# A change to a kernel

A Trainium2 kernel in Tile. Each change is traced through the code before it is run; then its result is given, and at the end why.

## The inputs

From the reference program:

~~~python
D_MODEL = 1024
BATCH = 1
SEQ = 512
DEPTH = 1
HEAD_DIM = 64
DILATED_GROUPS = ((128, 1), (512, 4), (2048, 16))
N_DIL = len(DILATED_GROUPS)
HEADS_PER_GROUP = 8
N_ATTN_HEADS = N_DIL * HEADS_PER_GROUP
ATTN_WIDTH = N_ATTN_HEADS * HEAD_DIM
ATTN_OUT_WIDTH = HEADS_PER_GROUP * HEAD_DIM
ATTN_BLOCK = 128
N_REL_BUCKETS = 32
REL_MAX_DISTANCE = 2048
D_INNER = 2 * D_MODEL
SSM_HEAD_DIM = 64
N_SSM_HEADS = D_INNER // SSM_HEAD_DIM
N_SSM_GROUPS = 4
HEADS_PER_SSM_GROUP = N_SSM_HEADS // N_SSM_GROUPS
D_STATE = 128
CONV_WIDTH = 4
SSD_CHUNK = 128
XBC_WIDTH = D_INNER + 2 * N_SSM_GROUPS * D_STATE
N_BRANCHES = 2
D_FF = -(-8 * D_MODEL // (3 * 256)) * 256
IN_PROJ_WIDTH = 3 * ATTN_WIDTH + D_INNER + XBC_WIDTH + N_SSM_HEADS + N_BRANCHES * D_MODEL
EPS = 1e-6
kernel_name = "hybrid_dilated_attn_ssd_gated_block"
_drawn_inputs = setup_inputs
def setup_inputs(seed: int = 0) -> dict:
    key = jax.random.key(seed)
    ks = jax.random.split(key, 20)
    f32 = jnp.float32
    nrm = lambda k, shape, scale: jax.random.normal(k, shape, f32) * scale
    dt0 = jnp.exp(jax.random.uniform(ks[5], (DEPTH, N_SSM_HEADS), f32, math.log(1e-3), math.log(1e-1)))
    return {
        "x": nrm(ks[0], (BATCH, SEQ, D_MODEL), 1.0),
        "norm1_w": 1.0 + nrm(ks[1], (DEPTH, D_MODEL), 0.02),
        "w_in": nrm(ks[2], (DEPTH, D_MODEL, IN_PROJ_WIDTH), D_MODEL ** -0.5),
        "conv_w": nrm(ks[3], (DEPTH, CONV_WIDTH, XBC_WIDTH), CONV_WIDTH ** -0.5),
        "conv_b": nrm(ks[4], (DEPTH, XBC_WIDTH), 0.02),
        "dt_bias": dt0 + jnp.log(-jnp.expm1(-dt0)),
        "a_log": jnp.log(jax.random.uniform(ks[6], (DEPTH, N_SSM_HEADS), f32, 1.0, 16.0)),
        "d_skip": 1.0 + nrm(ks[7], (DEPTH, N_SSM_HEADS), 0.1),
        "ssm_norm_w": 1.0 + nrm(ks[8], (DEPTH, D_INNER), 0.02),
        "w_attn_branch": nrm(ks[9], (DEPTH, ATTN_OUT_WIDTH, D_MODEL), ATTN_OUT_WIDTH ** -0.5),
        "w_ssm_branch": nrm(ks[10], (DEPTH, D_INNER, D_MODEL), D_INNER ** -0.5),
        "w_out": nrm(ks[11], (DEPTH, D_MODEL, D_MODEL), D_MODEL ** -0.5),
        "norm2_w": 1.0 + nrm(ks[12], (DEPTH, D_MODEL), 0.02),
        "w_ffn_in": nrm(ks[13], (DEPTH, D_MODEL, 2 * D_FF), D_MODEL ** -0.5),
        "w_ffn_out": nrm(ks[14], (DEPTH, D_FF, D_MODEL), D_FF ** -0.5),
        "rel_bias": nrm(ks[15], (N_REL_BUCKETS, N_ATTN_HEADS), 0.5),
        "final_norm_w": 1.0 + nrm(ks[16], (D_MODEL,), 0.02),
    }
def setup_inputs(seed=0):
    import zlib
    import numpy as np
    out = dict(_drawn_inputs(seed))
    spreads = {}
    factors = {'norm1_w': 3.174,
     'conv_b': 3.836,
     'ssm_norm_w': 5.367,
     'norm2_w': 4.333,
     'final_norm_w': 23.35,
     'd_skip': 41.698}
    for name, (base, spread) in spreads.items():
        noise = np.random.default_rng([zlib.crc32(name.encode()), seed]).standard_normal(out[name].shape)
        drawn = base * np.exp(spread * noise) if base else spread * noise
        out[name] = __import__('jax').numpy.asarray(drawn.astype(out[name].dtype))
    for name, factor in factors.items():
        out[name] = (out[name] * factor).astype(out[name].dtype)
    return out
~~~

## The kernel

This version passes the check below. Parts that the changes do not touch are left out, as marked.

~~~python
from contextlib import ExitStack
import numpy as np
import concourse.bass as bass
import concourse.tile as tile
from concourse import mybir
from concourse._compat import with_exitstack
F32 = mybir.dt.float32
F32R = mybir.dt.float32r
AF = mybir.ActivationFunctionType
ALU = mybir.AluOpType
P = 128
S = 512
D = 1024
KD = D // P
NCH = S // P
HEADS = 8
NSH = 32
NG = 4
DFF = 2816
NF = DFF // P
EPS = 1e-6
NEG = -1e30
WARM = 6
Q0, K0, Z0, X0, B0, C0, G0 = 0, 12, 24, 40, 56, 60, 64
LREL = (383, 255, 255)
OREL = (0, 383, 638)
NREL = 893
_c = 0
PRM = {}
# ... lines 30 to 32 left out
NPRM = _c
class Weights:
    def __init__(self, nc, pool, chunks, dma_ahead=2, split_ahead=1):
        self.nc, self.pool, self.chunks = nc, pool, chunks
        self.da, self.sa = dma_ahead, split_ahead
        self.i = self.loaded = self.split = 0
        self.raw, self.parts = {}, {}
    def pieces(self, i, kt):
        return [slice(k, k + 1) for k in range(kt)] if i == 0 else [slice(0, kt)]
    def load(self, ahead=None, between=None):
        while self.loaded < min(len(self.chunks), self.i + (self.da if ahead is None else ahead) + 1):
            i = self.loaded
            src = self.chunks[i]
            kt, n = src.shape[1:]
            t = self.pool.tile([P, KD * P], F32, tag="wraw", name=f"wraw{i}")[:, : kt * n]
            v = t.rearrange("p (k n) -> p k n", n=n)
            for ks in self.pieces(i, kt):
                self.nc.sync.dma_start(v[:, ks, :], src[:, ks, :])
                if between:
                    between.pop(0)()
            self.raw[i] = t
            self.loaded += 1
    def fill(self, ahead=None):
        self.load(ahead)
        while self.split < min(len(self.chunks), self.i + (self.sa if ahead is None else ahead) + 1):
            i = self.split
            kt, n = self.chunks[i].shape[1:]
            r = self.raw.pop(i)
            hi = self.pool.tile([P, KD * P], F32R, tag="whi", name=f"whi{i}")[:, : kt * n]
            lo = self.pool.tile([P, KD * P], F32R, tag="wlo", name=f"wlo{i}")[:, : kt * n]
            for ks in self.pieces(i, kt):
                cs = slice(ks.start * n, ks.stop * n)
                self.nc.scalar.activation(hi[:, cs], r[:, cs], AF.Copy)
                self.nc.vector.tensor_sub(lo[:, cs], r[:, cs], hi[:, cs])
            self.parts[i] = tuple(t.rearrange("p (k n) -> p k n", n=n) for t in (hi, lo)) + (kt,)
            self.split += 1
    def next(self):
        self.fill()
        p = self.parts.pop(self.i)
        self.i += 1
        return p
@with_exitstack
def trunk(ctx: ExitStack, tc: tile.TileContext, xT, w_in, w_v, w_dt, w_attn, w_ssm, w_out, w_fi, w_fo,
          prm_d, relb_d, ident_d, tri_d, sid_d, oneh_d, outT, dbg=None):
    nc = tc.nc
    ev, act, gp, pe = nc.vector, nc.scalar, nc.gpsimd, nc.tensor
    def dump(name, t):
        if dbg and name in dbg:
            nc.gpsimd.dma_start(dbg[name], t)
    def mm(out, lhsT, rhs, start=True, stop=True):
        pe.matmul(out, lhsT, rhs, start=start, stop=stop, skip_group_check=True)
    cst = ctx.enter_context(tc.tile_pool(name="cst", bufs=1))
    wp = ctx.enter_context(tc.tile_pool(name="wp", bufs=3))
    psp = ctx.enter_context(tc.tile_pool(name="psp", bufs=5, space=bass.MemoryType.PSUM))
    drm = ctx.enter_context(tc.tile_pool(name="drm", bufs=1, space=bass.MemoryType.DRAM))
    cnt = [0]
    def bank(tag="aux"):
        cnt[0] += 1
        return psp.tile([P, S], F32, tag=tag, name=f"{tag}{cnt[0]}", bufs=4)
    prm = cst.tile([P, NPRM], F32, name="prm")
    ident = cst.tile([P, P], F32, name="ident")
    tri = cst.tile([P, P], F32, name="tri")
    ones = cst.tile([P, P], F32, name="ones")
    mhalf = cst.tile([P, NCH], F32, name="mhalf")
    relb = cst.tile([33, 24], F32, name="relb")
    def par(name, i=0, w=1):
        a = PRM[name][0]
        return prm[:, a + i : a + i + w]
    wst = Weights(nc, wp, _chunk_plan(w_in, w_v, w_attn, w_ssm, w_out, w_fi, w_fo))
    late, quick, slow = [], [], []
    def advance(work):
        while work:
            try:
                next(work[0])
                return
            except StopIteration:
                work.pop(0)
    def hook(end):
        now = late[:]
        del late[:]
        for f in now:
            f()
        for work in list(quick):
            advance(work)
        if end:
            advance(slow)
    def drain():
        while late or any(quick) or slow:
            hook(True)
    def project(ps, rhs, first=True, last=True, at=None):
        h, l, kt = wst.next()
        for k in range(kt):
            xh, xl = rhs[k]
            mm(ps, h[:, k, :], xh, start=first and k == 0, stop=False)
            mm(ps, h[:, k, :], xl, start=False, stop=False)
            mm(ps, l[:, k, :], xh, start=False, stop=last and k == kt - 1)
            if at is not None:
                if k in at:
                    at[k]()
            elif k == 3 and kt == KD:
                hook(False)
        if at is None:
            hook(True)
        return ps
    def split(pool, src, tag, i, tags=None):
        hi = pool.tile([P, S], F32R, tag=f"{tag}h{i}", name=f"{tag}h{i}_{cnt[0]}")
        lo = pool.tile([P, S], F32R, tag=f"{tag}l{i}", name=f"{tag}l{i}_{cnt[0]}")
        act.activation(hi, src, AF.Copy)
        ev.tensor_sub(lo, src, hi)
        return hi, lo
    def square_sums(ps, sq, first, last):
        for tt in range(sq.shape[1] // P):
            mm(ps[:, tt * 64 : tt * 64 + 64], sq[:, tt * P : tt * P + P], ones[:, :64], start=first and tt == 0, stop=last)
    def inv_root(pool, ps, nt, n, eps, tag):
        cnt[0] += 1
        v = pool.tile([P, NCH], F32, tag=f"{tag}v", name=f"{tag}v{cnt[0]}")[:, :nt]
        ev.tensor_scalar(v, ps[:, 0 : nt * 64 : 64], 1.0 / n, eps, op0=ALU.mult, op1=ALU.add)
        r = pool.tile([P, NCH], F32, tag=f"{tag}r", name=f"{tag}r{cnt[0]}")[:, :nt]
        gp.tensor_tensor(r, v, mhalf[:, :nt], ALU.pow)
        return r
    def mean_pow(pool, parts, n, eps, tag):
        ps = bank()
        for i, sq in enumerate(parts):
            square_sums(ps, sq, i == 0, i == len(parts) - 1)
        return inv_root(pool, ps, parts[0].shape[1] // P, n, eps, tag)
    def spread(r):
        pb = bank()
        for tt in range(r.shape[1]):
            mm(pb[:, tt * P : tt * P + P], r[:, tt : tt + 1].to_broadcast([P, P]), ident, start=(tt == 0))
        return pb
    def perm(t):
        return t.rearrange("p (i r) -> p r i", r=4)
    def values(ps, g, c, rows, at=None):
        h, l, kt = wst.next()
        for tt in range(NCH):
            for k in range(kt):
                xh, xl = [perm(x)[:, tt, :] if g else x[:, tt * P : tt * P + P] for x in rows[c * kt + k]]
                mm(ps[tt], xh, h[:, k, :], start=(c == 0 and k == 0), stop=False)
                mm(ps[tt], xh, l[:, k, :], start=False, stop=False)
                mm(ps[tt], xl, h[:, k, :], start=False, stop=(c == 3 and k == kt - 1))
            if at is not None:
                if (c, tt) in at:
                    at[c, tt]()
            elif tt % 2:
                hook(tt == 3)
    hcw = cst.tile([P, 96], F32, name="hcw")
    hcb = cst.tile([P, 24], F32, name="hcb")
    dt, la, te, eE = [cst.tile([P, P], F32, name=n) for n in ("dt", "la", "te", "eE")]
    relw = [drm.tile([HEADS, P, LREL[g]], F32, name=f"relw{g}") for g in range(3)]
    la_d = drm.tile([NSH, S], F32, name="la_d")
    v_d = drm.tile([P, NCH, S], F32, name="v_d")
    xn_cm = tc.tile_pool(name="xn", bufs=1, reuse_waits="tile", side="right")
    xnp = xn_cm.__enter__()
    order = tc.manual_schedule(engines={mybir.EngineType.PE, mybir.EngineType.DVE, mybir.EngineType.Activation})
    order.__enter__()
    with tc.tile_pool(name="s0", bufs=1, reuse_waits="tile") as s0:
        xt = [s0.tile([P, S], F32, name=f"x{k}") for k in range(KD)]
        xu = [tuple(s0.tile([P, S], F32R, name=f"xu{n}{k}") for n in "hl") for k in range(KD)]
        v0 = s0.tile([P, NCH, S], F32, name="v0")
        rv = s0.tile([HEADS, NREL], F32, name="rv")
        laf = s0.tile([32, S], F32, name="laf")
        t128 = s0.tile([P, S], F32, name="t128")
        ssum = s0.tile([P, S], F32, name="ssum")
        col = s0.tile([P, 32], F32, name="col")
        v, ab, e, ri, ss, s2, h, dta = [s0.tile([P, P], F32, name=f"c{i}") for i in range(8)]
        wd = s0.tile([P, KD, 32], F32, name="wd")
        sid = s0.tile([P, 64], F32, name="sid")
        oneh = s0.tile([33, NREL], F32, name="oneh")
        rb1 = s0.tile([P, S], F32, name="rb1")
        def load_x(k):
            nc.sync.dma_start(xt[k], xT[k * P : (k + 1) * P, :])
        nc.scalar.dma_start(prm, prm_d)
        wst.load(0, [lambda: load_x(0), lambda: load_x(1)])
        for k in (2, 3):
            load_x(k)
        wst.load(1)
        for k in range(4, KD):
            load_x(k)
        nc.sync.dma_start(wd, w_dt)
        wst.load()
        for t, src in ((ident, ident_d), (sid, sid_d), (relb[:32, :], relb_d), (oneh, oneh_d), (tri, tri_d)):
            nc.gpsimd.dma_start(t, src)
        ev.memset(ones, 1.0)
        ev.memset(mhalf, -0.5)
        ev.memset(col, 0.0)
        ev.memset(col[:, 0:1], 1.0)
        ev.memset(relb[32:33, :], 1.0)
        act.activation(v[:, :NCH], mhalf, AF.Exp)
        pv = [bank("mm") for _ in range(NCH)]
        pq, pd = bank(), bank()
        for i in range(WARM):
            mm(pd[:, :P], ones, ones)
        wst.fill(0)
        sqs = []
        for k in range(KD):
            hi, lo = xu[k]
            act.activation(hi, xt[k], AF.Copy, scale=par("n1", k))
            ev.scalar_tensor_tensor(lo, xt[k], par("n1", k), hi.bitcast(F32), op0=ALU.mult, op1=ALU.subtract)
            q = s0.tile([P, S], F32, name=f"sq1_{k}")
            if k % 2:
                act.activation(q, xt[k], AF.Square)
            else:
                gp.tensor_mul(q, xt[k], xt[k])
            sqs.append(q)
            if k == 2:
                wst.fill(1)
        ev.tensor_scalar(hcw, par("cw", 0, 96), 0.5, None, op0=ALU.mult)
        ev.tensor_scalar(hcb, par("cb", 0, 24), 0.5, None, op0=ALU.mult)
        ev.tensor_mul(wd, wd, par("n1", 0, KD).unsqueeze(2).to_broadcast([P, KD, 32]))
        ch = lambda t: t.rearrange("p (c h) -> p c h", h=32)
        r1 = []
        def rel_rows(g):
            o, n = OREL[g], LREL[g]
            ps = bank()
            mm(ps[:HEADS, :n], relb[:, g * HEADS : (g + 1) * HEADS], oneh[:, o : o + n])
            act.activation(rv[:, o : o + n], ps[:HEADS, :n], AF.Copy)
            nc.sync.dma_start(relw[g], rv[:, o : o + n].unsqueeze(1).to_broadcast([HEADS, P, n]))
        def column_sums():
            for k in range(KD):
                r = slice(32 * (k % 4), 32 * (k % 4) + 32)
                mm(pq[r, :], col, sqs[k], start=(k < 4), stop=(k >= 4))
            act.activation(ssum, pq, AF.Copy)
        def steps():
            for k in range(KD):
                r = slice(32 * (k % 4), 32 * (k % 4) + 32)
                mm(pd[r, :], wd[:, k, :], xt[k], start=(k < 4), stop=(k >= 4))
            act.activation(t128, pd, AF.Copy)
        def first_root():
            ps = bank()
            square_sums(ps, ssum, True, True)
            r1.append(inv_root(s0, ps, NCH, D, EPS, "n1"))
        def steps_by_token():
            pt = bank()
            for c in range(NCH):
                mm(pt[:, c * 64 : c * 64 + 64], t128[:, c * P : c * P + P], sid, start=(c == 0))
            for c in range(NCH):
                ev.scalar_tensor_tensor(v[:, c * 32 : c * 32 + 32], pt[:, c * 64 : c * 64 + 32], r1[0][:, c : c + 1],
                                        par("dtb", 0, 32), op0=ALU.mult, op1=ALU.add)
        def softplus():
            ev.scalar_tensor_tensor(ab, v, -1.0, v, op0=ALU.mult, op1=ALU.max)
            act.activation(e, ab, AF.Exp, scale=-1.0)
            ev.tensor_scalar(v, v, 0.0, None, op0=ALU.max)
            ev.tensor_scalar(ri, e, 2.0, None, op0=ALU.add)
            ev.reciprocal(ri, ri)
            ev.tensor_mul(ss, e, ri)
            ev.tensor_mul(s2, ss, ss)
            ev.tensor_scalar(h, s2, 1.0 / 15, None, op0=ALU.mult)
            for c in (13, 11, 9, 7, 5, 3):
                ev.scalar_tensor_tensor(h, h, 1.0 / c, s2, op0=ALU.add, op1=ALU.mult)
            ev.scalar_tensor_tensor(h, h, 1.0, ss, op0=ALU.add, op1=ALU.mult)
            ev.scalar_tensor_tensor(dt, h, 2.0, v, op0=ALU.mult, op1=ALU.add)
            ax = s0.tile([P, 32], F32, name="ax")
            act.activation(ax, par("alog", 0, 32), AF.Exp)
            ev.scalar_tensor_tensor(ch(dta), ch(dt), -1.0, ax.unsqueeze(1).to_broadcast([P, NCH, 32]), op0=ALU.mult, op1=ALU.mult)
        xn = []
        xm, todo = {}, []
        def normalised(ks):
            for k in ks:
                xm[k] = s0.tile([P, S], F32, tag="xm", name=f"xm{k}", bufs=3)
                ev.scalar_tensor_tensor(xm[k], xt[k], par("n1", k), rb1, op0=ALU.mult, op1=ALU.mult)
                hi = xnp.tile([P, S], F32R, name=f"xnh{k}")
                lo = xnp.tile([P, S], F32R, name=f"xnl{k}")
                xn.append((hi, lo))
                act.activation(hi, xm[k], AF.Copy)
                todo.append(k)
                if len(todo) > 1 or k == KD - 1:
                    for _ in range(len(todo) if k == KD - 1 else 1):
                        i = todo.pop(0)
                        (gp if i % 2 else ev).tensor_sub(xn[i][1], xm[i], xn[i][0])
        def first_rows():
            act.activation(rb1, spread(r1[0]), AF.Copy)
        def keep(tt):
            act.activation(v0[:, tt, :], pv[tt], AF.Copy, scale=r1[0][:, tt : tt + 1])
        def decays():
            pl = bank()
            mm(pl[:, :P], tri, dta)
            mm(pl[:, P : 2 * P], ones, dta, start=False)
            act.activation(la, pl[:, :P], AF.Copy)
            act.activation(eE, pl[:, P : 2 * P], AF.Exp)
            ev.tensor_sub(te, pl[:, P : 2 * P], la)
            act.activation(te, te, AF.Exp)
        def decay_rows():
            pf = bank()
            for c in range(NCH):
                pe.transpose(pf[:32, c * P : c * P + P], la[:, c * 32 : c * 32 + 32], ident)
            act.activation(laf, pf[:32, :], AF.Copy)
            gp.dma_start(la_d, laf)
            dump("dt", dt)
            dump("la", laf)
        at = {(1, 3): column_sums, (2, 0): steps, (2, 1): first_root, (2, 3): steps_by_token, (3, 0): first_rows}
        at[3, 0] = lambda: (first_rows(), normalised(range(0, 2)), keep(0))
        at[3, 1] = lambda: (normalised(range(2, 4)), keep(1))
        at[3, 2] = lambda: (normalised(range(4, 6)), keep(2))
        at[3, 3] = lambda: (normalised(range(6, 8)), keep(3), nc.sync.dma_start(v_d, v0))
        for c in range(NCH):
            values(pv, 0, c, xu, at)
        softplus()
        pb0 = project(bank("mm"), xn, at={1: lambda: rel_rows(0), 3: lambda: rel_rows(1), 6: lambda: rel_rows(2)})
        pc0 = project(bank("mm"), xn, at={1: decays, 6: decay_rows})
    order.__exit__(None, None, None)
    sbr_cm = tc.tile_pool(name="sbr", bufs=1, reuse_waits="tile")
    sbrp = sbr_cm.__enter__()
    holder = {}
    sbr = [None] * KD
    ssm = [None] * 16
    def conv_silu(pool, ps, t, tag, bufs):
        acc = pool.tile([P, S], F32, tag="acc", name=f"acc{t}", bufs=2)
        w = lambda i: par("cw", t * 4 + i)
        act.activation(acc, ps, AF.Identity, bias=hcb[:, t : t + 1], scale=hcw[:, t * 4 + 3 : t * 4 + 4])
        for d in range(1, 4):
            ev.scalar_tensor_tensor(acc[:, d:], ps[:, : S - d], hcw[:, t * 4 + 3 - d : t * 4 + 4 - d], acc[:, d:],
                                    op0=ALU.mult, op1=ALU.add)
        th = pool.tile([P, S], F32, tag="th", name=f"th{t}", bufs=2)
        act.activation(th, acc, AF.Tanh)
        out = pool.tile([P, S], F32, tag=tag, name=f"{tag}_{t}", bufs=bufs)
        ev.scalar_tensor_tensor(out, th, 1.0, acc, op0=ALU.add, op1=ALU.mult)
        return out
    with tc.tile_pool(name="sp", bufs=1, reuse_waits="tile") as sp:
        yg = {}
        zs, xf, xm = {}, {}, {}
        def rows(t):
            lab = sp.tile([P, 2, S], F32, tag="lab", name=f"lab{t}", bufs=2)
            nc.sync.dma_start(lab, la_d[2 * t : 2 * t + 2, :].partition_broadcast(P))
            return lab
        def pair(t, g, Bt, Cf, cbm, lab):
            h0 = 2 * t
            x_tm = xm.pop(t)
            xw = sp.tile([P, 3, 2, 64], F32, tag="xw", name=f"xw{t}", bufs=2)
            de = te.rearrange("p (c h) -> p c h", h=32)[:, 0:3, h0 : h0 + 2]
            ev.tensor_mul(xw, x_tm[:, 0:3, :].rearrange("p c (e d) -> p c e d", e=2), de.unsqueeze(3).to_broadcast([P, 3, 2, 64]))
            a = sp.tile([P, 2, S], F32, tag="a", name=f"a{t}", bufs=2)
            for e in range(2):
# ... lines 365 to 368 left out
            act.activation(a, a, AF.Exp)
            ev.tensor_mul(a, a, cbm.rearrange("p c n -> p (c n)").unsqueeze(1).to_broadcast([P, 2, S]))
            ce = sp.tile([P, 2, S - P], F32, tag="ce", name=f"ce{t}", bufs=2)
            act.activation(ce, lab[:, :, P:], AF.Exp)
            gp.tensor_mul(ce, ce, Cf[:, P:].unsqueeze(1).to_broadcast([P, 2, S - P]))
            yield
            pst = bank()
            for c in range(3):
                mm(pst[:, c * P : c * P + P], Bt[:, c, :], xw[:, c].rearrange("p e d -> p (e d)"), start=(c == 0))
            Sx = sp.tile([P, 3, P], F32, tag="S", name=f"S{t}", bufs=2)
            act.activation(Sx[:, 0, :], pst[:, :P], AF.Copy)
            for c in (1, 2):
                for e in range(2):
                    i = c * 32 + h0 + e
                    ev.scalar_tensor_tensor(Sx[:, c, e * 64 : e * 64 + 64], Sx[:, c - 1, e * 64 : e * 64 + 64], eE[:, i : i + 1],
                                            pst[:, c * P + e * 64 : c * P + e * 64 + 64], op0=ALU.mult, op1=ALU.add)
            yield
            py = bank()
            for e in range(2):
# ... lines 388 to 393 left out
            y = sp.tile([P, S], F32, tag="yg", name=f"yg{t}", bufs=5)
            ev.scalar_tensor_tensor(y, xf.pop(t), par("dsk", t), py, op0=ALU.mult, op1=ALU.add)
            dump(f"y{t}", y)
            gp.tensor_mul(y, y, zs.pop(t))
            yg[t] = y
            if t % 4 == 0:
                yg[g, "s"] = sp.tile([P, S], F32, tag="sqs", name=f"sqs{g}", bufs=1)
                act.activation(yg[g, "s"], y, AF.Square)
            else:
                sq = sp.tile([P, S], F32, tag="sq", name=f"sq{t}", bufs=1)
                act.activation(sq, y, AF.Square)
                gp.tensor_add(yg[g, "s"], yg[g, "s"], sq)
            yield
            if t % 4 == 3:
                quick[1].append(group_end(g))
        def group_end(g):
            r = mean_pow(sp, [yg.pop((g, "s"))], 512, 4.0 * EPS, "gn")
            yield
            pb = spread(r)
            rb = sp.tile([P, S], F32, tag="gnb", name=f"gnb{g}")
            act.activation(rb, pb, AF.Copy)
            yield
            for t in range(4 * g, 4 * g + 4):
                y = yg.pop(t)
                ev.scalar_tensor_tensor(y, y, par("nsw", t), rb, op0=ALU.mult, op1=ALU.mult)
                dump(f"ssm{t}", y)
                cnt[0] += 1
                ssm[t] = split(holder["ssm"], y, "ssm", t % 8)
                if t % 2:
                    yield
        def ssm_half(j, half):
            ps = project(bank("mm"), [ssm[8 * half + i] for i in range(8)])
            if half == 0:
                sbr[j] = sbrp.tile([P, S], F32, name=f"sbr{j}")
                act.activation(sbr[j], ps, AF.Copy)
            else:
                ev.tensor_add(sbr[j], sbr[j], ps)
        def transposed(src, tag, bufs, name, t=None):
            out = sp.tile([P, NCH, P], F32, tag=tag, name=name, bufs=bufs)
            def go():
                pt = bank()
                for c in range(NCH):
                    pe.transpose(pt[:, c * P : c * P + P], src[:, c * P : c * P + P], ident)
                if t is None:
                    act.activation(out, pt.rearrange("p (c n) -> p c n", c=NCH), AF.Copy)
                else:
                    for c in range(NCH):
                        for e in range(2):
                            i = c * 32 + 2 * t + e
                            act.activation(out[:, c, e * 64 : e * 64 + 64], pt[:, c * P + e * 64 : c * P + e * 64 + 64],
                                           AF.Copy, scale=dt[:, i : i + 1])
            late.append(go)
            return out
        ssm_cm = tc.tile_pool(name="ssm", bufs=1, reuse_waits="tile", side="right")
        holder["ssm"] = ssm_cm.__enter__()
        quick += [[], []]
        for g in range(NG):
            ps = project(bank("mm"), xn) if g else pb0
            Bf = conv_silu(sp, ps, 16 + g, "Bf", 1)
            Bt = transposed(Bf, "Bt", 2, f"Bt{g}")
            ps = project(bank("mm"), xn) if g else pc0
            Cf = conv_silu(sp, ps, 20 + g, "Cf", 2)
            cbm = sp.tile([P, NCH, P], F32, tag="cbm", name=f"cbm{g}", bufs=2)
            def scores(Bf=Bf, Cf=Cf, cbm=cbm):
                pc = bank()
                for c in range(NCH):
                    mm(pc[:, c * P : c * P + P], Bf[:, c * P : c * P + P], Cf[:, c * P : c * P + P], start=(c == 0))
                ev.tensor_mul(cbm, pc.rearrange("p (c n) -> p c n", c=NCH), tri.unsqueeze(1).to_broadcast([P, NCH, P]))
            late.append(scores)
            for p in range(4):
                t = 4 * g + p
                ps = project(bank("mm"), xn)
                xf[t] = conv_silu(sp, ps, t, "xf", 3)
                dump(f"xf{t}", xf[t])
                xm[t] = transposed(xf[t], "xm", 3, f"xtm{t}", t)
                lab = rows(t)
                ps = project(bank("mm"), xn)
                th = sp.tile([P, S], F32, tag="th", name=f"thz{t}", bufs=2)
                act.activation(th, ps, AF.Tanh, scale=0.5)
                zs[t] = sp.tile([P, S], F32, tag="zs", name=f"zs{t}", bufs=3)
                ev.scalar_tensor_tensor(zs[t], th, 1.0, ps, op0=ALU.add, op1=ALU.mult)
                quick[0].append(pair(t, g, Bt, Cf, cbm, lab))
            if g == 2:
                for j in range(KD):
                    ssm_half(j, 0)
        pv = [bank("mm") for _ in range(NCH)]
        for c in range(4):
            values(pv, 1, c, xn)
    attn = [None] * 4
    mscr = [drm.tile([S, 2], F32, name=f"mscr{i}") for i in range(4)]
    nscr = [drm.tile([S, 2], F32, name=f"nscr{i}") for i in range(4)]
    dscr = [drm.tile([S, 2], F32, name=f"dscr{i}") for i in range(4)]
    ahl_cm = tc.tile_pool(name="ahl", bufs=1, reuse_waits="tile", side="right")
    with tc.tile_pool(name="ap", bufs=1, reuse_waits="tile") as ap:
        def tl(shape, tag, name, bufs):
            return ap.tile(shape, F32, tag=tag, name=name, bufs=bufs)
        def regular(t):
            return t.rearrange("p (r i) -> p r i", r=4)
        def softmax_pair(hp, q, k):
            nat = lambda d: d.rearrange("(b p) e -> p b e", p=P)
            stp = lambda d: d.rearrange("(i r) e -> i r e", r=4)
            Ls = []
            m0 = tl([P, NCH, 2], "m0", f"m0_{hp}", 2)
            m1 = tl([P, NCH, 2], "m1", f"m1_{hp}", 2)
            for e in range(2):
# ... lines 499 to 501 left out
                T1 = tl([P, 256], "T1", f"T1_{h}", 2)
                skew = lambda g: relw[g][h].rearrange("a b -> (a b)")[127 : 127 + P * (LREL[g] - 1)].rearrange(
                    "(q w) -> q w", w=LREL[g] - 1)
                nc.sync.dma_start(T0, skew(0)[:, :256])
                nc.sync.dma_start(T1[:, :P], skew(1)[:, :P])
                nc.sync.dma_start(T1[:, P:], skew(2)[:, :P])
                L0 = tl([P, 896], "L0", f"L0_{h}", 2)
                L1 = tl([P, 1024], "L1", f"L1_{h}", 2)
# ... lines 510 to 556 left out
            PT = []
            for e in range(2):
                L0, L1 = Ls[e]
                P0 = tl([P, 896], "P0", f"P0_{hp}_{e}", 2)
                P1 = tl([P, 1024], "P1", f"P1_{hp}_{e}", 2)
                for src, dst, n in ((L0, P0, 7), (L1, P1, 8)):
                    for s in range(0, n, 4):
                        m = min(4, n - s)
                        pt = bank()
                        for i in range(m):
                            pe.transpose(pt[:, i * P : i * P + P], src[:, (s + i) * P : (s + i + 1) * P], ident)
                        if s == 0:
                            act.activation(dst[:, : m * P], pt[:, : m * P], AF.Copy)
                        else:
                            ev.tensor_copy(dst[:, s * P : (s + m) * P], pt[:, : m * P])
                PT.append((P0, P1))
                yield
            o0, o1 = bank(), bank()
            for e in range(2):
# ... lines 576 to 578 left out
                for j in range(4):
                    w = 256 if j < 3 else P
                    mm(o0[er, j * P : j * P + w], vt[0][:, j, hc], P0[:, j * 256 : j * 256 + w], start=(j == 0))
                for r in range(4):
                    for g in (1, 2):
                        mm(o1[er, r * P : r * P + P], vt[g][:, r, hc], P1[:, (2 * r + g - 1) * P : (2 * r + g) * P],
                           start=(r == 0 and g == 1))
            rd = tl([P, NCH, 2], "rd", f"rd_{hp}", 2)
# ... lines 587 to 589 left out
            for e in range(2):
                for b in range(4):
                    mm(pr[e * 64 : e * 64 + 64, b * P : b * P + P], rd[:, b, e : e + 1].to_broadcast([P, 64]), ident, start=(b == 0))
            t = tl([P, S], "ot", f"ot{hp}", 2)
            act.activation(perm(t), regular(o1), AF.Copy)
            ev.tensor_add(t, t, o0)
            ev.tensor_mul(t, t, pr)
            dump(f"attn{hp}", t)
            if hp == 0:
                holder["ahl"] = ahl_cm.__enter__()
            attn[hp] = split(holder["ahl"], t, "at", hp)
            yield
        def ttr(out, ps, T, m):
            ev.tensor_tensor_reduce(out, ps, T, 1.0, -3.0e38, op0=ALU.add, op1=ALU.max, accum_out=m)
        vt = [tl([P, NCH, S], f"vt{g}", f"vt{g}", 1) for g in range(3)]
        def keep_values(g):
            for tt in range(NCH):
                act.activation(vt[g][:, tt, :], pv[tt], AF.Copy)
        keep_values(1)
        pv = [bank("mm") for _ in range(NCH)]
        for c in range(4):
            values(pv, 2, c, xn)
        keep_values(2)
        nc.sync.dma_start(vt[0], v_d)
        drain()
        del quick[:]
        for j in range(KD):
            ssm_half(j, 1)
            dump(f"sbr{j}", sbr[j])
        ssm_cm.__exit__(None, None, None)
        for hp in range(4):
            q, k = [], []
            for g in range(3):
                ps = project(bank("mm"), xn)
                t = tl([P, S], f"q{g}", f"q{g}_{hp}", 2)
                if g == 0:
                    act.activation(t, ps, AF.Copy, scale=0.125)
                else:
                    act.activation(regular(t), perm(ps), AF.Copy, scale=0.125)
                q.append(t)
                ps = project(bank("mm"), xn)
                t = tl([P, S], f"k{g}", f"k{g}_{hp}", 2)
                if g == 0:
                    act.activation(t, ps, AF.Copy)
                else:
                    ev.tensor_copy(regular(t), perm(ps))
                k.append(t)
            slow.append(softmax_pair(hp, q, k))
        for j in range(KD):
            ps = project(bank("mm"), xn)
            t = tl([P, S], "ot", f"g1_{j}", 2)
            act.activation(t, ps, AF.Tanh, scale=0.5)
            ev.scalar_tensor_tensor(sbr[j], t, 1.0, sbr[j], op0=ALU.add, op1=ALU.mult)
        drain()
    mg_cm = tc.tile_pool(name="mg", bufs=1, reuse_waits="tile")
    mgp = mg_cm.__enter__()
    merged = []
    for j in range(KD):
        pg = project(bank("mm"), xn)
        th = mgp.tile([P, S], F32, tag="th", name=f"g0_{j}", bufs=2)
        act.activation(th, pg, AF.Tanh, scale=0.5)
        pa = project(bank("mm"), attn)
        ev.scalar_tensor_tensor(th, th, 1.0, pa, op0=ALU.add, op1=ALU.mult)
        ev.tensor_add(th, th, sbr[j])
        dump(f"mg{j}", th)
        merged.append(split(mgp, th, "mg", j))
    ahl_cm.__exit__(None, None, None)
    xn_cm.__exit__(None, None, None)
    hp_ = ctx.enter_context(tc.tile_pool(name="h1", bufs=1, reuse_waits="tile", side="right"))
    h1, h1w = [], []
    h1a = hp_.tile([P, KD, S], F32, name="h1a")
    ssq = None
    for j in range(KD):
        t = h1a[:, j, :]
        nc.scalar.dma_start(t, xT[j * P : (j + 1) * P, :])
        ps = project(bank("mm"), merged)
        ev.scalar_tensor_tensor(t, ps, 0.5, t, op0=ALU.mult, op1=ALU.add)
        dump(f"h1_{j}", t)
        h1.append(t)
        hi = hp_.tile([P, S], F32R, name=f"h1h{j}")
        lo = hp_.tile([P, S], F32R, name=f"h1l{j}")
        act.activation(hi, t, AF.Copy, scale=par("n2", j))
        ev.scalar_tensor_tensor(lo, t, par("n2", j), hi.bitcast(F32), op0=ALU.mult, op1=ALU.subtract)
        h1w.append((hi, lo))
        sq = hp_.tile([P, S], F32, tag="sq", name=f"sq2_{j}", bufs=2)
        act.activation(sq, t, AF.Square)
        if j == 0:
            ssq = hp_.tile([P, S], F32, tag="ssq", name="ssq2")
# ... lines 678 to 682 left out
    fp = ctx.enter_context(tc.tile_pool(name="ffn", bufs=1, reuse_waits="tile"))
    rb2 = fp.tile([P, S], F32, name="rb2")
    def second_norm():
        r = mean_pow(fp, [ssq], D, EPS, "n2")
        late.append(lambda: act.activation(rb2, spread(r), AF.Copy))
# ... lines 688 to 690 left out
    for j in range(NF):
        pg, pu = pend
        gs = fp.tile([P, S], F32, tag="gs", name=f"gs{j}", bufs=2)
        ev.tensor_mul(gs, pg, rb2)
        th = fp.tile([P, S], F32, tag="fth", name=f"fth{j}", bufs=2)
        act.activation(th, gs, AF.Tanh, scale=0.5)
        us = fp.tile([P, S], F32, tag="us", name=f"us{j}", bufs=2)
# ... lines 698 to 704 left out
    for j in range(KD - 1):
        ps = bank("mm")
# ... lines 707 to 709 left out
        ev.scalar_tensor_tensor(t, ps, 0.5, t, op0=ALU.mult, op1=ALU.add)
        sq = hp_.tile([P, S], F32, tag="sq", name=f"sq3_{j}", bufs=2)
        act.activation(sq, t, AF.Square)
        if j == 0:
            ssq = hp_.tile([P, S], F32, tag="ssq", name="ssq3")
# ... lines 715 to 717 left out
        act.activation(t, t, AF.Copy, scale=par("nf", j))
    j = KD - 1
    t = h1[j]
    HS = S // 2
    parts = [wst.next() for _ in range(0, NF, 8)]
    for hf in range(2):
        cs = slice(hf * HS, hf * HS + HS)
        ps = bank("mm")[:, :HS]
# ... lines 726 to 734 left out
        sq = fp.tile([P, HS], F32, tag="sq4", name=f"sq4_{hf}", bufs=2)
# ... lines 736 to 738 left out
        rb = fp.tile([P, HS], F32, tag="rb3", name=f"rb3_{hf}", bufs=2)
# ... lines 740 to 770 left out
def _buckets(dist):
    big = 16 + (np.log(np.maximum(dist, 1).astype(np.float32) / 16) / np.log(128.0).astype(np.float32) * 16).astype(np.int32)
    return np.where(dist < 16, dist, np.minimum(big, 31))
def _constants():
    ident = np.eye(P, dtype=np.float32)
    tri = np.triu(np.ones((P, P), np.float32))
    oneh = np.zeros((33, NREL), np.float32)
# ... lines 778 to 791 left out
def _blocks(w):
    k, n = w.shape
    return np.ascontiguousarray(w.reshape(k // P, P, n // P, P).transpose(2, 1, 0, 3))
def _pack(i):
# ... lines 796 to 798 left out
    def put(name, v):
        lo, hi = PRM[name]
        prm[:, lo:hi] = v
# ... lines 802 to 811 left out
    ident, tri, oneh = _constants()
    a, b, c = 2 * 12 * P, 3 * 12 * P, 36 * P + 2048 + 3072
    return dict(
# ... lines 815 to 824 left out
        relb=np.ascontiguousarray(f(i["rel_bias"])),
        ident=ident,
        tri=tri,
        sid=np.tile(np.eye(32, dtype=np.float32), (4, 2)),
        oneh=oneh,
    )
def kernel(**inputs):
    import concourse.bacc as _bacc
    from concourse.bass_utils import run_bass_kernel_spmd as _run
    nc = _bacc.Bacc("TRN2", target_bir_lowering=False, num_devices=1)
    arrays = _pack(inputs)
    args = [nc.dram_tensor(n, a.shape, F32, kind="ExternalInput").ap() for n, a in arrays.items()]
    out = nc.dram_tensor("outT", (D, S), F32, kind="ExternalOutput").ap()
    with tile.TileContext(nc, schedule_with_timeline_sim=True) as tc:
        trunk(tc, *args, out)
    r = _run(nc, [arrays], core_ids=[0])
    return np.ascontiguousarray(r.results[0]["outT"].T)[None]
~~~

## The check

Each version is built for the chip and then run in the instruction-level simulator with its race detector on. The run must end, and the outputs must be finite and agree with the reference within bounds. A version can fail by a data race, a semaphore race, a deadlock, NaN or inf, wrong values, a read of memory that it has not written, or a refusal by the build. The simulator fills memory that was never written with NaN and refuses most reads of bytes that still belong to an earlier tile. Tile gives a tile its slot at its first write; tiles of one tag take their slots in the order in which the code first writes them, while other ready work may be reordered; a deadlock over slots is found when the kernel is built. The race detector takes semaphore waits and drains, with what follows from them, as order. Queue order serves between TensorE's matmuls and transposes, except in the row-tile case below; on another engine it does not order a compute instruction's write after an earlier compute instruction's read, whatever the distance. It also counts as data races, when nothing orders them, two engines on one PSUM bank and 32-partition quadrant, reads included; two matmuls from different row tiles of one tiling mode into one bank and quadrant; and two Pool instructions in which different Q7 cores both read or both write the same 16 partitions, the cores being counted from each operand's start partition. A wait on an engine's compute instruction covers its earlier compute instructions. Most reads of SBUF or PSUM bytes last written under another tensor's name are refused, padding included.

## Change 1, to the kernel above

~~~diff
--- before.py
+++ after.py
@@ -52,7 +52,7 @@
                     between.pop(0)()
             self.raw[i] = t
             self.loaded += 1
-    def fill(self, ahead=None):
+    def fill(self, ahead=None, between=None):
         self.load(ahead)
         while self.split < min(len(self.chunks), self.i + (self.sa if ahead is None else ahead) + 1):
             i = self.split
@@ -64,6 +64,8 @@
                 cs = slice(ks.start * n, ks.stop * n)
                 self.nc.scalar.activation(hi[:, cs], r[:, cs], AF.Copy)
                 self.nc.vector.tensor_sub(lo[:, cs], r[:, cs], hi[:, cs])
+                if between:
+                    between.pop(0)()
             self.parts[i] = tuple(t.rearrange("p (k n) -> p k n", n=n) for t in (hi, lo)) + (kt,)
             self.split += 1
     def next(self):
@@ -160,9 +162,19 @@
         for tt in range(r.shape[1]):
             mm(pb[:, tt * P : tt * P + P], r[:, tt : tt + 1].to_broadcast([P, P]), ident, start=(tt == 0))
         return pb
+    def rel_rows(pool, g):
+        o, n = OREL[g], LREL[g]
+        oneh, rv = [pool.tile([P, S], F32, tag=f"sbr{2 * g + i}", name=f"rel{i}_{g}") for i in range(2)]
+        nc.gpsimd.dma_start(oneh[:33, :n], oneh_d[:, o : o + n])
+        def go():
+            ps = bank()
+            mm(ps[:HEADS, :n], relb[:, g * HEADS : (g + 1) * HEADS], oneh[:33, :n])
+            act.activation(rv[:HEADS, :n], ps[:HEADS, :n], AF.Copy)
+            nc.gpsimd.dma_start(relw[g], rv[:HEADS, :n].unsqueeze(1).to_broadcast([HEADS, P, n]))
+        return go
     def perm(t):
         return t.rearrange("p (i r) -> p r i", r=4)
-    def values(ps, g, c, rows, at=None):
+    def values(ps, g, c, rows, keep, at=None):
         h, l, kt = wst.next()
         for tt in range(NCH):
             for k in range(kt):
@@ -170,6 +182,8 @@
                 mm(ps[tt], xh, h[:, k, :], start=(c == 0 and k == 0), stop=False)
                 mm(ps[tt], xh, l[:, k, :], start=False, stop=False)
                 mm(ps[tt], xl, h[:, k, :], start=False, stop=(c == 3 and k == kt - 1))
+            if c == 3:
+                keep(tt)
             if at is not None:
                 if (c, tt) in at:
                     at[c, tt]()
@@ -180,7 +194,7 @@
     dt, la, te, eE = [cst.tile([P, P], F32, name=n) for n in ("dt", "la", "te", "eE")]
     relw = [drm.tile([HEADS, P, LREL[g]], F32, name=f"relw{g}") for g in range(3)]
     la_d = drm.tile([NSH, S], F32, name="la_d")
-    v_d = drm.tile([P, NCH, S], F32, name="v_d")
+    v_d = [drm.tile([P, NCH, S], F32, name=f"v_d{g}") for g in range(2)]
     xn_cm = tc.tile_pool(name="xn", bufs=1, reuse_waits="tile", side="right")
     xnp = xn_cm.__enter__()
     order = tc.manual_schedule(engines={mybir.EngineType.PE, mybir.EngineType.DVE, mybir.EngineType.Activation})
@@ -189,7 +203,6 @@
         xt = [s0.tile([P, S], F32, name=f"x{k}") for k in range(KD)]
         xu = [tuple(s0.tile([P, S], F32R, name=f"xu{n}{k}") for n in "hl") for k in range(KD)]
         v0 = s0.tile([P, NCH, S], F32, name="v0")
-        rv = s0.tile([HEADS, NREL], F32, name="rv")
         laf = s0.tile([32, S], F32, name="laf")
         t128 = s0.tile([P, S], F32, name="t128")
         ssum = s0.tile([P, S], F32, name="ssum")
@@ -197,7 +210,6 @@
         v, ab, e, ri, ss, s2, h, dta = [s0.tile([P, P], F32, name=f"c{i}") for i in range(8)]
         wd = s0.tile([P, KD, 32], F32, name="wd")
         sid = s0.tile([P, 64], F32, name="sid")
-        oneh = s0.tile([33, NREL], F32, name="oneh")
         rb1 = s0.tile([P, S], F32, name="rb1")
         def load_x(k):
             nc.sync.dma_start(xt[k], xT[k * P : (k + 1) * P, :])
@@ -210,8 +222,8 @@
             load_x(k)
         nc.sync.dma_start(wd, w_dt)
         wst.load()
-        for t, src in ((ident, ident_d), (sid, sid_d), (relb[:32, :], relb_d), (oneh, oneh_d), (tri, tri_d)):
-            nc.gpsimd.dma_start(t, src)
+        for t, src in ((ident, ident_d), (sid, sid_d), (tri, tri_d), (relb[:32, :], relb_d)):
+            nc.sync.dma_start(t, src)
         ev.memset(ones, 1.0)
         ev.memset(mhalf, -0.5)
         ev.memset(col, 0.0)
@@ -222,9 +234,8 @@
         pq, pd = bank(), bank()
         for i in range(WARM):
             mm(pd[:, :P], ones, ones)
-        wst.fill(0)
         sqs = []
-        for k in range(KD):
+        def split_x(k):
             hi, lo = xu[k]
             act.activation(hi, xt[k], AF.Copy, scale=par("n1", k))
             ev.scalar_tensor_tensor(lo, xt[k], par("n1", k), hi.bitcast(F32), op0=ALU.mult, op1=ALU.subtract)
@@ -234,19 +245,17 @@
             else:
                 gp.tensor_mul(q, xt[k], xt[k])
             sqs.append(q)
-            if k == 2:
-                wst.fill(1)
+        wst.fill(0, [lambda: split_x(0), lambda: split_x(1)])
+        split_x(2)
+        split_x(3)
+        wst.fill(1)
+        for k in range(4, KD):
+            split_x(k)
         ev.tensor_scalar(hcw, par("cw", 0, 96), 0.5, None, op0=ALU.mult)
         ev.tensor_scalar(hcb, par("cb", 0, 24), 0.5, None, op0=ALU.mult)
         ev.tensor_mul(wd, wd, par("n1", 0, KD).unsqueeze(2).to_broadcast([P, KD, 32]))
         ch = lambda t: t.rearrange("p (c h) -> p c h", h=32)
         r1 = []
-        def rel_rows(g):
-            o, n = OREL[g], LREL[g]
-            ps = bank()
-            mm(ps[:HEADS, :n], relb[:, g * HEADS : (g + 1) * HEADS], oneh[:, o : o + n])
-            act.activation(rv[:, o : o + n], ps[:HEADS, :n], AF.Copy)
-            nc.sync.dma_start(relw[g], rv[:, o : o + n].unsqueeze(1).to_broadcast([HEADS, P, n]))
         def column_sums():
             for k in range(KD):
                 r = slice(32 * (k % 4), 32 * (k % 4) + 32)
@@ -271,14 +280,18 @@
         def softplus():
             ev.scalar_tensor_tensor(ab, v, -1.0, v, op0=ALU.mult, op1=ALU.max)
             act.activation(e, ab, AF.Exp, scale=-1.0)
+            yield
             ev.tensor_scalar(v, v, 0.0, None, op0=ALU.max)
             ev.tensor_scalar(ri, e, 2.0, None, op0=ALU.add)
             ev.reciprocal(ri, ri)
             ev.tensor_mul(ss, e, ri)
+            yield
             ev.tensor_mul(s2, ss, ss)
             ev.tensor_scalar(h, s2, 1.0 / 15, None, op0=ALU.mult)
             for c in (13, 11, 9, 7, 5, 3):
                 ev.scalar_tensor_tensor(h, h, 1.0 / c, s2, op0=ALU.add, op1=ALU.mult)
+                if c == 9:
+                    yield
             ev.scalar_tensor_tensor(h, h, 1.0, ss, op0=ALU.add, op1=ALU.mult)
             ev.scalar_tensor_tensor(dt, h, 2.0, v, op0=ALU.mult, op1=ALU.add)
             ax = s0.tile([P, 32], F32, name="ax")
@@ -320,15 +333,15 @@
             dump("dt", dt)
             dump("la", laf)
         at = {(1, 3): column_sums, (2, 0): steps, (2, 1): first_root, (2, 3): steps_by_token, (3, 0): first_rows}
-        at[3, 0] = lambda: (first_rows(), normalised(range(0, 2)), keep(0))
-        at[3, 1] = lambda: (normalised(range(2, 4)), keep(1))
-        at[3, 2] = lambda: (normalised(range(4, 6)), keep(2))
-        at[3, 3] = lambda: (normalised(range(6, 8)), keep(3), nc.sync.dma_start(v_d, v0))
+        at[3, 0] = lambda: (first_rows(), normalised(range(0, 2)))
+        at[3, 1] = lambda: normalised(range(2, 4))
+        at[3, 2] = lambda: normalised(range(4, 6))
+        at[3, 3] = lambda: (normalised(range(6, 8)), nc.sync.dma_start(v_d[0], v0))
         for c in range(NCH):
-            values(pv, 0, c, xu, at)
-        softplus()
-        pb0 = project(bank("mm"), xn, at={1: lambda: rel_rows(0), 3: lambda: rel_rows(1), 6: lambda: rel_rows(2)})
-        pc0 = project(bank("mm"), xn, at={1: decays, 6: decay_rows})
+            values(pv, 0, c, xu, keep, at)
+        chain = softplus()
+        pb0 = project(bank("mm"), xn, at={k: lambda: next(chain, None) for k in (0, 2, 4, 6)})
+        pc0 = project(bank("mm"), xn, at={2: decays, 6: decay_rows})
     order.__exit__(None, None, None)
     sbr_cm = tc.tile_pool(name="sbr", bufs=1, reuse_waits="tile")
     sbrp = sbr_cm.__enter__()
@@ -424,7 +437,7 @@
         def ssm_half(j, half):
             ps = project(bank("mm"), [ssm[8 * half + i] for i in range(8)])
             if half == 0:
-                sbr[j] = sbrp.tile([P, S], F32, name=f"sbr{j}")
+                sbr[j] = sbrp.tile([P, S], F32, tag=f"sbr{j}", name=f"sbr{j}")
                 act.activation(sbr[j], ps, AF.Copy)
             else:
                 ev.tensor_add(sbr[j], sbr[j], ps)
@@ -460,6 +473,8 @@
                     mm(pc[:, c * P : c * P + P], Bf[:, c * P : c * P + P], Cf[:, c * P : c * P + P], start=(c == 0))
                 ev.tensor_mul(cbm, pc.rearrange("p (c n) -> p c n", c=NCH), tri.unsqueeze(1).to_broadcast([P, NCH, P]))
             late.append(scores)
+            if g == 1:
+                late.extend([rel_rows(sbrp, i) for i in range(3)])
             for p in range(4):
                 t = 4 * g + p
                 ps = project(bank("mm"), xn)
@@ -477,8 +492,17 @@
                 for j in range(KD):
                     ssm_half(j, 0)
         pv = [bank("mm") for _ in range(NCH)]
+        vs = {}
+        def stage(tt):
+            if tt % 2 == 0:
+                vs[0] = sp.tile([P, 2, S], F32, tag="a", name=f"vs{tt}", bufs=2)
+            act.activation(vs[0][:, tt % 2, :], pv[tt], AF.Copy)
+            if tt % 2:
+                nc.sync.dma_start(v_d[1][:, tt - 1 : tt + 1, :], vs[0])
         for c in range(4):
-            values(pv, 1, c, xn)
+            values(pv, 1, c, xn, stage)
+        drain()
+        del quick[:]
     attn = [None] * 4
     mscr = [drm.tile([S, 2], F32, name=f"mscr{i}") for i in range(4)]
     nscr = [drm.tile([S, 2], F32, name=f"nscr{i}") for i in range(4)]
@@ -602,17 +626,11 @@
         def ttr(out, ps, T, m):
             ev.tensor_tensor_reduce(out, ps, T, 1.0, -3.0e38, op0=ALU.add, op1=ALU.max, accum_out=m)
         vt = [tl([P, NCH, S], f"vt{g}", f"vt{g}", 1) for g in range(3)]
-        def keep_values(g):
-            for tt in range(NCH):
-                act.activation(vt[g][:, tt, :], pv[tt], AF.Copy)
-        keep_values(1)
+        for g in range(2):
+            nc.sync.dma_start(vt[g], v_d[g])
         pv = [bank("mm") for _ in range(NCH)]
         for c in range(4):
-            values(pv, 2, c, xn)
-        keep_values(2)
-        nc.sync.dma_start(vt[0], v_d)
-        drain()
-        del quick[:]
+            values(pv, 2, c, xn, lambda tt: act.activation(vt[2][:, tt, :], pv[tt], AF.Copy))
         for j in range(KD):
             ssm_half(j, 1)
             dump(f"sbr{j}", sbr[j])
~~~

### Trace

1. Hunks in order.
   - `fill` gains `between`, called after each split piece.
   - A new outer `rel_rows(pool, g)` puts `oneh` and `rv` in tags `sbr0` to `sbr5`; its DMAs are on gpsimd.
   - `values` gains `keep`, called when `c == 3`.
   - `v_d` becomes two DRAM tiles.
   - `s0` loses `rv` and `oneh`; the constant loads move to sync.
   - `split_x` replaces the loop body.
   - `softplus` becomes a generator stepped inside `pb0`; `decays` moves from k=1 to k=2 of `pc0`.
   - `sbr[j]` takes an explicit tag.
   - `late` is extended at `g == 1`.
   - `stage` copies group 1 values into tag `a`, then to `v_d[1]`; `drain()` moves before `sp` closes.
   - `vt[0]` and `vt[1]` come from DRAM, and `vt[2]` from a lambda.

2. `fill(0, [two lambdas])`. Chunk 0 is split by pieces of one k. `rows[c * kt + k]` over four c with eight rows gives kt=2, which the two lambdas of the passing `wst.load(0, [...])` also fit. Trip k=0: `hi`, `lo`, then `split_x(0)`; trip k=1: `split_x(1)`. The list is then empty and nothing over-pops. `sqs` is appended in order 0, 1, 2, 3, then 4 to 7 after `fill(1)`, so `column_sums` indexes the right squares. Chunk 1 is split before `values` c=1 needs it, and `xu[2]` and `xu[3]` come before that. No order on PE, DVE or ACT points backwards.

3. Constants on sync: `ident, sid, tri, relb[:32]` follow `wst.load()`. Could that queue wait on a later consumer? At i=0 only chunks 0 to 2 are loaded, into `wraw` with three buffers, so no slot is awaited. `ev.memset(relb[32:33, :], 1.0)` and the DMA cover disjoint rows, and the matmul reads all 33. All four tiles still have a writer before use.

4. `keep(tt)` in `values`, c=3. For tt=0, `act.activation(v0[:, 0, :], pv[0], AF.Copy, scale=r1[0][:, 0:1])` now precedes `first_rows`. Who wrote `r1[0]`? `first_root` at (2, 1) appended it, earlier in ACT's manual order. The matmul with `stop=(c == 3 and k == kt - 1)` was issued just before. At tt=3, `keep(3)` runs before `at[3,3]` issues the DMA of `v0` to `v_d[0]`, so all four slices are written. The PE instructions it awaits are already issued, which excludes a cycle.

5. `softplus` in pieces. Its yields fall after `e`, after `ss`, and after the c=9 step, giving four segments; calls at k=0, 2, 4, 6 give four `next`. The fourth runs c=7, 5, 3, then `dt`, `ax`, `dta`, and ends with the default None. Is a closure name rebound in between? `h` inside `values` and `project` is a local of those functions, and nothing between `chain = softplus()` and `project` assigns `h`, `v` or `e` in `trunk`. `decays` reads `dta` in the next projection at k=2, and `decay_rows` reads `la` at k=6. All producers are issued earlier.

6. `rel_rows(sbrp, i)` for i=0, 1, 2. Tags are sbr0/sbr1, sbr2/sbr3, sbr4/sbr5, each [128, 512] F32, the shape of `sbr[j]`. n is 383, 255, 255, within 512 and one 2 KiB bank. The DMA writes `oneh[:33, :n]` and the matmul reads exactly that; ACT writes `rv[:HEADS, :n]` and the DMA reads exactly that. No stale padding is read. All of them are called at once to build the list, so tiles and loads come first and `go` runs in the next hook.
   Does a slot cycle with `sbr[j]` arise? Those are first written in `ssm_half(j, 0)` at the end of g=2. By then every `go` has been emitted in the first hook of g=1, and the earlier tile's last accessors (matmul for `oneh`, DMA for `rv`) depend on nothing later. The slot wait is met.

7. Operands of those accesses. The matmul writes a PSUM bank from SBUF; ACT reads PSUM; the gpsimd DMAs touch SBUF and DRAM only, with equal dtypes. The broadcast DMA has 8×128 rows of n contiguous elements, so about 1024 descriptors a side for g=0. At 16 bytes that is 16 KiB a side, whereas the Trainium skill gives the software rings a carveout of 16 KiB per partition on groups of 16 partitions. The source repeats, which is allowed; the destination names each element once. Banks: each `go` takes one `aux` bank, freed by its ACT copy, and `scores` takes one freed by its multiply; four rotate without a hold across later code.

8. `relw` readers are in `softmax_pair` after the `ap` pool opens. The DRAM tiles are now written in g=1, still earlier in program order, and the accesses carry tile dependencies. Moving the write to gpsimd therefore does not lose its completion wait.

9. `stage` on tag `a`, two buffers, shared with `pair`. Can `vs2` wait on a pair whose last read is emitted later? Each pair takes three advances, and the fourth pops it. Pair 14 is appended after t=14; t=15's two projections give four advances, so it is finished. Pair 15 starts in `values(pv, 1, ...)`: c=0 tt=1 writes its `a`, tt=3 does the states, c=1 tt=1 issues the `py` segment, tt=3 pops it and starts `group_end(3)`. At c=3, tt=0 `vs0` is written, and at tt=2 `vs2`. Pair 15's last read has been emitted two c earlier, so neither slot depends on later code.
   Shapes: `vs[0]` is [128, 2, 512] and goes to `v_d[1][:, 0:2, :]`, then `[:, 2:4, :]`. Both slices of each `vs` are written by ACT before its DMA.

10. Early `drain()`: `group_end(3)` has segments at c=1 tt=3, c=2 tt=1, tt=3, c=3 tt=1, and finishes at c=3 tt=3. Little or nothing remains; `slow` is empty, so the loop ends. `ssm[8..15]` exist before `ssm_half(j, 1)`. Its `ssm` pool stays open until after those reads.

11. `vt`: two sync DMAs load [128, 4, 512] from `v_d[0]` and `v_d[1]`, both fully written. The new `pv` takes the four `mm` banks after the ACT copies in `stage` have read the old ones; the lambda looks up `pv` at call time, hence the new banks, and fills all four slices of `vt[2]`. Later `softmax_pair` reads all three. The left-out lines there are not guessed at.

12. Space: `s0` shrinks, `sbr` keeps its eight 2 KiB tags, and `sp` gains no tag. Nothing grows beyond DRAM.

13. Weighing: no step left an open fault. The riskiest access is the shared tag `a` in `stage`; step 9's hook count closes it, with `quick` emitting pair 15's `py` at c=1. A smaller risk is the gpsimd broadcast store, whose rows fit the descriptor space. The forecast is a pass.

Verdict before the run: it passes the check (chance of passing: 82 in 100).

### Result

The version passed the check.

## Why change 1 passed

A near version read memory that it had not written, or went out of bounds:

~~~text
RuntimeError: Attempt to read data for sbuf tensor relb_71 (id: 11) accessed memory that's partially uninitialized
~~~

From that version to this one:

~~~diff
--- before.py
+++ after.py
@@ -223,5 +223,5 @@
         nc.sync.dma_start(wd, w_dt)
         wst.load()
-        for t, src in ((ident, ident_d), (sid, sid_d), (tri, tri_d)):
+        for t, src in ((ident, ident_d), (sid, sid_d), (tri, tri_d), (relb[:32, :], relb_d)):
             nc.sync.dma_start(t, src)
         ev.memset(ones, 1.0)
~~~

The near version breaks the reloading of the constants. `relb` is a [33, 24] tile with two writers: `ev.memset(relb[32:33, :], 1.0)` fills row 32, and the DMA of `relb_d` into `relb[:32, :]` fills rows 0 to 31. The moved `rel_rows` reads all 33 rows through `relb[:, g * HEADS : (g + 1) * HEADS]`.

The change rewrites the list that feeds that DMA and moves it from gpsimd to sync. The entry `(relb[:32, :], relb_d)` must survive the rewrite, and it does.

The near version's list ends at `(tri, tri_d)`. Its message says a read of `relb_71` touched memory that is "partially uninitialized". That fits one written row out of 33. The message does not name the reader; likely it is the matmul in `rel_rows`, the only use of `relb` in the printed lines besides its writers.

The rule, from the stated check and the message, is that most reads of bytes never written are refused. `oneh` is now loaded per group by its own DMA into `oneh[:33, :n]`, exactly the region the matmul reads, so it has no such gap.

On a chip. No chip run of this version is shown, and a pass in the simulator leaves that open.

The trace in hindsight. Step 3 decided it: it pairs the DMA of `relb[:32]` with the memset of row 32 and with a matmul that "reads all 33". The near run confirms that the DMA is needed; it kept the memset, so it does not test that writer.

Two wordings are false. Step 6 has every `go` emitted "in the first hook of g=1"; the B and C projections of g=1 run four hooks before `late.extend`, so it is the first hook after that, in the next projection, still well before `ssm_half(j, 0)`. Step 4 places the writer of `r1[0]` "earlier in ACT's manual order"; `inv_root` writes it with `gp.tensor_tensor`, a Pool instruction outside the manual engines, so the order comes from Tile's tracked dependency.

The counts in steps 5, 9 and 10 and the sizes in step 6 hold on recount. Step 9 partly rests on left-out lines of `pair` for the last read of `a`; step 2 takes kt=2 although `_chunk_plan` is left out. The pass settles, for the simulator, the slot doubts on `sbr0` to `sbr5` and tag `a`, and the early `drain()`.

To carry over. When a change rewrites a list of constant loads, check each tile that is filled in parts: every row the later matmul reads needs its own writer, and a memset of one row does not cover the rest.
